# A change to a kernel

A Trainium2 kernel in raw Bass. Each change is traced through the code before it is run; then its result is given, and at the end why.

## The inputs

From the reference program:

~~~python
D_MODEL = 1024
BATCH = 1
SEQ = 512
DEPTH = 2
CHUNK = 64
N_MIXERS = 2
N_A = (DEPTH + 1) // 2
N_B = DEPTH // 2
D_RNN = D_MODEL
RG_BLOCKS = 4
RG_BW = D_RNN // RG_BLOCKS
CONV_W = 4
RG_C = 8.0
SB_HEADS = 16
SB_HEAD_DIM = D_MODEL // SB_HEADS
Q_BLOCK = 128
D_FF = int(math.ceil(8 * D_MODEL / 3 / 256) * 256)
RMS_EPS = 1e-6
DEPTH_2 = 1
GRID_W = 64
HEAD_DIM = 64
NA_HEADS = 8
NA_KH_MAX = 8
NA_KW = 16
NA_QBLK = 16
NA_BAND = 2 * NA_KW
NA_W = NA_HEADS * HEAD_DIM
GQA_HEADS = 8
GQA_KV_HEADS = 2
GQA_QBLK = 128
ROPE_THETA = 10000.0
GQA_Q_W = GQA_HEADS * HEAD_DIM
GQA_KV_W = GQA_KV_HEADS * HEAD_DIM
MEM_TOKENS = 256
MEM_HEADS = 4
MEM_HEAD_DIM = 128
MEM_W = MEM_HEADS * MEM_HEAD_DIM
N_BRANCH = 3
BRANCH_WIDTH = 512
GATE_W = N_BRANCH * D_MODEL
IN_W = 3 * NA_W + GQA_Q_W + 2 * GQA_KV_W + MEM_W + GATE_W
N_EXPERTS = 16
EC_CAPACITY_FACTOR = 2
D_FF_EXPERT = 1024
LN_EPS = 1e-5
DN_ALPHA = (2 * DEPTH_2) ** 0.25
DN_BETA = (8 * DEPTH_2) ** -0.25
NEG_INF = -1e30
def setup_inputs(seed=0):
    out = dict(first_inputs(seed))
    for name, value in second_inputs(seed + 1).items():
        if name != "x":
            out[name + "_2"] = value
    return out
def setup_inputs(seed=0):
    import zlib
    import numpy as np
    out = dict(_drawn_inputs(seed))
    spreads = {}
    factors = {'norm_mix_g': 2.92,
     'a_b_r': 8.0,
     'a_b_i': 8.0,
     'b_gate_2': 8.0,
     'na_rpb_2': 29.273,
     'gqa_q_gain_2': 8.0,
     'gqa_k_gain_2': 8.0,
     'ln2_b_2': 2.75}
    for name, (base, spread) in spreads.items():
        noise = np.random.default_rng([zlib.crc32(name.encode()), seed]).standard_normal(out[name].shape)
        drawn = base * np.exp(spread * noise) if base else spread * noise
        out[name] = __import__('jax').numpy.asarray(drawn.astype(out[name].dtype))
    for name, factor in factors.items():
        out[name] = (out[name] * factor).astype(out[name].dtype)
    return out
~~~

## The kernel

This version passes the check below. Parts that the changes do not touch are left out, as marked.

~~~python
import math
from collections import namedtuple
from contextlib import ExitStack
import numpy as np
import concourse.bass as bass
from concourse import mybir
F = mybir.dt.float32
R = mybir.dt.float32r
B16 = mybir.dt.bfloat16
ALU = mybir.AluOpType
ACT = mybir.ActivationFunctionType
AX = mybir.AxisListType
T = 512
D = 1024
DC = 8
FF = 2816
FH = 11
ALPHA = 2.0 ** 0.25
RMS_EPS = 1e-6
LN_EPS = 1e-5
NRAW = 6
NLATE = 4
NSPL = 3
AHEAD = 2
NE = 16
CAP = 64
NEARLY = 10
NRING = 16
HALVED = (0, 1, 2)
SPARE = ((4, 23), (0, 39), (1, 39))
NBACK = 4
NGATE = 5
NWARM = 21
VEC = {}
# ... lines 35 to 40 left out
NVEC = _at
CST = {}
# ... lines 43 to 47 left out
NCST = _at
NORMS = (("gmix", 0), ("gffn", 0), ("gmix", 8), ("gffn", 8), ("gfin", 0))
OFF = (0, 512, 1024, 896)
WID = (512, 384, 256, 128)
BAND = (0, 8, 24, 32)
class Signal:
    def __init__(self, sem, known, step=1):
        self.sem, self.known, self.step, self.n, self.at = sem, known, step, 0, {}
    def did(self, *event):
        self.n += self.step
        self.at[event] = self.n
        return self.sem, self.step
    def also(self, *event):
        self.at[event] = self.n
    def __call__(self, *event):
        return self.sem, self.known[event] if self.known is not None else 1
Group = namedtuple("Group", "units total n rhs fresh k0")
Part = namedtuple("Part", "u first tiles ends")
class Order:
    def __init__(self):
        self.steps, self.units, self.groups = [], [], {}
        self.bank, self.before = {}, {}
        self.free, self.freed = list(range(8)), {}
        self.rounded = set()
    def add(self, *step):
        self.steps.append(step)
    def claim(self, *key):
        b = self.free.pop(0)
        self.bank[key], self.before[key] = b, self.freed.get(b)
    def release(self, key, signal, *event):
        b = self.bank[key]
        assert b not in self.free
        self.freed[b] = (signal, event)
        self.free.append(b)
    def only(self, *which):
        self.free = list(which)
    def unit(self, name, idx, tiles):
        self.units.append((name, idx, tiles))
        return len(self.units) - 1
    def group(self, key, units, rhs, fresh=False, n=T, k0=0):
        parts = [u if isinstance(u, Part) else Part(self.unit(*u), 0, u[2], True) for u in units]
        self.groups[key] = Group(parts, sum(p.tiles for p in parts), n, rhs, fresh, k0)
        self.claim(*key)
    def tiles(self, key, k0, k1):
        g, k = self.groups[key], 0
        for p in g.units:
            a, b = max(k, k0), min(k + p.tiles, k1)
            if a < b:
                if a == k and p.first == 0:
                    self.add("split_low" if p.u + AHEAD in self.rounded else "split", p.u + AHEAD)
                self.add("mm", key, a, b)
            k += p.tiles
    def lin(self, key, units, rhs, fresh=False, n=T, k0=0):
        self.group(key, units, rhs, fresh, n, k0)
        self.tiles(key, 0, self.groups[key].total)
    def lin_steps(self, key, units, rhs, done, fresh=False, n=T, size=4):
        self.group(key, units, rhs, fresh, n)
        total = self.groups[key].total
        for k in range(0, total, size):
            self.tiles(key, k, min(k + size, total))
            if k + size >= total:
                done()
            yield
    def last(self, key):
        return "g", *key
def step(gen, n=1):
    for _ in range(n):
        if gen is not None:
            next(gen, None)
def finish(gen):
    for _ in gen:
        pass
def rglru_order(o):
    def x(c):
        o.lin(("x", c), [("win", (8 + c,), 8)], "h")
    def x_scaled(c):
        o.add("x_scaled", c)
        o.release(("x", c), "scaled", "x", c)
    def gates(n):
        u = len(o.units)
        o.units.append(("wri", (n,), 8))
        o.add("split", u + AHEAD)
        for p in range(2):
            for w in range(2):
                o.claim("ri", n, p, w)
        o.add("gates", n, u)
    def sigmoid(n, p, w):
        o.add("sigmoid", n, p, w)
        o.release(("ri", n, p, w), "gate", "ri", n, p, w)
    def sigmoids(n):
        for p in range(2):
            for w in range(2):
                sigmoid(n, p, w)
    def gt(c):
        o.lin(("gt", c), [("win", (c,), 8)], "h")
    def gelu_in(c):
        o.add("gelu_in", c // 2, c % 2)
        o.release(("gt", c), "scaled", "gt", c)
    def scan(n):
        o.add("gelu", n)
        o.add("scan", n)
    def out(c, last):
        key = ("out", 0, c, "last") if last else ("out", 0, c)
        add_x(o, key, c)
        if last or c > 3:
            o.add("high", 1, c)
            o.add("low", 1, c)
# ... lines 155 to 157 left out
    halves = [("win", (8, slice(None), slice(4 * i, 4 * i + 4)), 4) for i in range(2)]
    o.group(("x", 0), halves, "h", True)
    for c in range(DC):
        o.add("high", 0, c)
        o.add("low", 0, c)
        if c < 2:
            o.add("split", c)
    o.tiles(("x", 0), 0, 8)
    o.add("squares")
    x(1)
    o.group(("x", 2), [("win", (10,), 8)], "h")
    o.tiles(("x", 2), 0, 3)
    rest(o, 0)
    o.tiles(("x", 2), 3, 8)
    o.add("lam", 0)
    x_scaled(0)
# ... lines 174 to 200 left out
    for n in range(1, 3):
# ... lines 202 to 217 left out
        if n == 2:
            o.rounded.add(len(o.units) + AHEAD)
            o.add("split_high", len(o.units) + AHEAD)
        o.add("x_high", c + 1)
        o.add("x_low", c + 1)
        o.add("decay", n)
        o.add("decay_in", n, 0)
        gelu_in(2 * n)
        gt(2 * n + 1)
        o.add("decay_in", n, 1)
        o.add("decay_root", n)
        gelu_in(2 * n + 1)
    def out_part(c):
        o.lin(("out", 0, c), [("wout", (c, slice(None), slice(0, 6)), 6)], "y", fresh=c == 0)
    gates(3)
    o.add("gelu", 2)
    gt(6)
    o.add("scan", 2)
    sigmoids(3)
    gt(7)
    o.add("scan_out", 2)
    o.add("decay", 3)
    o.add("decay_in", 3, 0)
    gelu_in(6)
    o.add("decay_in", 3, 1)
    out_part(0)
    o.add("decay_root", 3)
    gelu_in(7)
    out_part(1)
    o.add("gelu", 3)
    out(0, False)
    o.add("scan", 3)
    out_part(2)
    out(1, False)
    o.add("scan_out", 3)
    out_part(3)
    out(2, False)
    out(3, False)
    u = o.unit("wout", (slice(0, 4), slice(None), slice(6, 8)), 8)
    for c in range(4):
        o.lin(("out", 0, c, "last"), [Part(u, 2 * c, 2, c == 3)], "y", fresh=c == 0, k0=6)
        out(c, True)
    for c in range(4, DC):
        o.lin(("out", 0, c), [("wout", (c,), 8)], "y")
        out(c, False)
def rest(o, n):
    o.claim("rs", n)
    o.add("rest", n)
    o.release(("rs", n), "root", "rs", n)
def add_x(o, key, c, mul=1.0):
    o.add("add_x", key, c, mul)
    o.release(key, "xup", *key)
def ffn_order(o, layer, norm):
    for half in range(2):
        for f in range(FH):
            i = half * FH + f
            o.lin(("g", layer, i), [("wg", (layer, i), 8)], "h", fresh=i == 0)
            o.group(("u", layer, i), [("wu", (layer, i), 8)], "h")
            o.tiles(("u", layer, i), 0, 4)
            if i == 0:
                rest(o, norm - 1)
            o.tiles(("u", layer, i), 4, 8)
            o.add("swiglu", layer, half, f)
            o.release(("g", layer, i), "scaled", "g", layer, i)
# ... lines 282 to 290 left out
def sb_order(o):
    def project():
        for c in range(DC):
            for i in range(3):
                def done(c=c, i=i):
                    if c == 0 and i == 0:
                        o.bank[("rs", 2)], o.before[("rs", 2)] = 0, at[0]
                        o.add("rest", 2)
                        at[0] = ("root", ("rs", 2))
                    o.add("qkv", c, i)
                    o.release(("qkv", c, i), "scaled", "qkv", c, i)
# ... lines 302 to 307 left out
        for c in range(0, DC, 2):
            def done(c=c):
                add_x(o, ("out", 1, c), c)
            work = o.lin_steps(("out", 1, c), [("wbo", (c, slice(None), slice(0, DC - 1)), DC - 1)], "o", done,
                               fresh=c == 0, size=2)
            step(work)
# ... lines 314 to 317 left out
    def natural(c):
        o.claim("vn", c)
        o.add("vn", c)
        o.release(("vn", c), "turned", "vn", c)
    def values(c):
        o.claim("val", c)
        o.add("values", c)
        o.add("heads", c)
        o.release(("val", c), "lo", "o", c)
    o.add("sb_consts")
    at = [o.freed.get(b) for b in range(6)]
    o.only(6, 7)
    fill = project()
    step(fill, 13)
    for c in range(DC):
        o.add("scores", c, at if c == 0 else [])
        o.add("stick", c, 0)
        if c:
            values(c - 1)
        o.add("weigh", c, 0)
        step(fill, 4 if c == 0 else 3)
        o.add("stick", c, 1)
        o.add("weigh", c, 1)
        step(fill, 2)
        o.add("turn_w", c, 0)
        step(fill, 3 if c in (0, DC - 1) else 2)
        o.add("turn_w", c, 1)
        step(fill, 3 if c == 0 else 5)
    values(DC - 1)
    finish(fill)
    for b in range(6):
        o.freed[b] = ("soft", ("t", DC - 1, b // 3))
    o.only(0, 1, 2, 3, 4, 5, 6, 7)
    added = []
    def halves():
        while added:
            c = added.pop(0)
            o.add("high", 3, c)
            o.add("low", 3, c)
    for c in range(DC):
        key = ("out", 1, c)
        if c % 4 == 0:
            u = o.unit("wbo", (slice(c, c + 3, 2), slice(None), DC - 1), 2)
        if c % 2:
            o.group(key, [("wbo", (c,), 8)], "o")
            o.tiles(key, 0, 1)
            halves()
            o.tiles(key, 1, 8)
        else:
            key = ("out", 1, c, "last")
            o.lin(key, [Part(u, c % 4 // 2, 1, c % 4 == 2)], "o", fresh=c == 0, k0=DC - 1)
        add_x(o, key, c)
        added.append(c)
    halves()
def mixer2_order(o):
    o.late = len(o.units)
    o.claim("mask")
    o.claim("mask2")
    o.add("m2_consts")
    for n in range(2):
        o.release((("mask",), ("mask2",))[n], "gated", "mask", n)
    obank = {b: o.freed.get(b) for b in (6, 7)}
    o.only(0, 1, 2, 3, 4, 5)
    oring = [0]
    gates = set()
    started = [-1]
    there = set()
    def claim_out(*key):
        b = 6 + oring[0] % 2
        oring[0] += 1
        o.bank[key], o.before[key] = b, obank[b]
    def release_out(key, signal, *event):
        obank[o.bank[key]] = (signal, event)
    def natural(key):
        o.claim(*key)
        o.add("natural", key)
        o.release(key, "turned", *key)
    def gate(g, d, size=4):
        def done():
            o.add("gate2", g, d)
            o.release(("gate", g, d), "scaled", "gate", g, d)
        gates.add((g, d))
        yield from o.lin_steps(("gate", g, d), [("w2", (22 + 8 * g + d,), 8)], "h", done, size=size)
    def branch(g, d, size=4):
        def done():
            o.add("branch", g, d)
            o.release(("br", g, d), "gated", "br", g, d)
        if (g, d) not in gates:
            yield from gate(g, d, size)
        yield from o.lin_steps(("br", g, d), [("wbr", (g, d), 4)], ("yp", g), done, fresh=d == 0, size=size)
    def branches(g, size=4):
        for d in range(DC):
            yield from branch(g, d, size)
    def mem_query(h):
        def done():
            if h == 0:
                rest(o, 4)
                o.claim("floor")
                o.add("floor")
                o.release(("floor",), "roped", "floor")
            started[0] = h
            o.add("qm", h)
            o.release(("qm", h), "scaled", "qm", h)
        yield from o.lin_steps(("qm", h), [("w2", (18 + h,), 8)], "h", done, fresh=h == 0)
    def staged(groups, work, counts, lag=2, then=None, defer=False):
        units = [(g, u) for g in groups for u in range(g["n"])]
        for i in range(len(units) + lag):
            if i < len(units):
                g, u = units[i]
                while u == 0 and not g["there"]():
                    step(work)
                g["score"](u, i % 3)
            step(work, counts[i % len(counts)])
            if then:
                then()
            then = None
            if i >= lag:
                g, u = units[i - lag]
                then = g["turn"](u, (i - lag) % 3)
        if then and lag == 1:
# ... lines 438 to 440 left out
        finish(work)
        if then and not defer:
            then()
        return then
    def rope(name, tile, size=4):
        def done():
            if name == "k":
                o.add("rope_a", name)
                o.release(("rope", name), "scaled", "rope", name)
            else:
                o.add("query", name)
                o.release(("rope", name), "sq", "rope", name)
                o.add("exchange", name)
# ... lines 454 to 483 left out
    for j in range(4):
        u = o.unit("wmkv", (slice(4, 8), slice(None), slice(2 * j, 2 * j + 2)), 8)
        o.add("split", u + AHEAD)
        o.add("mv", j, u)
        if j > 1:
# ... lines 489 to 493 left out
        def score(u, k):
            key = ("ms", h, u)
            o.claim(*key)
            o.add("mem_score", h, u, k)
            o.release(key, "prob", *key)
        def turn(u, k):
            key = ("mt", h, u)
            o.claim(*key)
            o.add("mem_turn", h, u, k)
            o.release(key, "turn", *key)
            def values():
                claim_out("mo", h)
                o.add("mem_values", h)
                release_out(("mo", h), "lo", "b", 8 + h)
            return values if u == 3 else None
        return {"n": 4, "there": lambda: started[0] >= h, "score": score, "turn": turn}
    def values_gq():
        def done():
            o.add("vg")
            o.release(("vg",), "scaled", "vg")
        yield from o.lin_steps(("vg",), [("w2", (17,), 8)], "h", done)
        natural(("vgn",))
# ... lines 516 to 535 left out
        def score(u, k):
            for y in range(2):
                o.claim("gs", c, u, y)
            o.add("gqa_score", c, u)
            for y in range(2):
                o.release(("gs", c, u, y), "prob", "gs", c, u, y)
# ... lines 542 to 547 left out
            def values():
                if u == 1:
                    claim_out("go", c)
                o.add("gqa_values", c, u)
                if u == 3:
                    release_out(("go", c), "lo", "b", 4 + c)
# ... lines 554 to 558 left out
                def done(name=name):
                    o.add(name, c)
                    o.release((name, c), "scaled", name, c)
# ... lines 562 to 571 left out
        def score(u, k):
            for y in range(2):
                o.claim("ns", c, u, y)
            o.add("na_score", c, u)
            for y in range(2):
                o.release(("ns", c, u, y), "masked", "ns", c, u, y)
# ... lines 578 to 585 left out
            def values():
                if u == 0:
                    claim_out("no", c)
                o.add("na_values", c, u)
                if u == 3:
                    release_out(("no", c), "lo", "b", c)
# ... lines 592 to 594 left out
    def gqa_work():
        br = branches(2, 2)
        for c in range(1, 4):
            q = rope(f"q{c}", 12 + c, 2)
            for w in "qqqqbbqbbqbb" if c == 1 else "qqqqbbqbbqbbbb":
                step(q if w == "q" else br)
                yield
        yield from br
        yield from na_pairs[0]["qkv"]()
    def na_work():
        br = branches(1, 2)
        for c in range(1, 4):
            q = na_pairs[c]["qkv"]()
            for w in "qqqqqqqqqqqqbbbbqqbbbbbbbb":
                step(q if w == "q" else br)
                yield
        yield from br
        for d in range(2):
            yield from gate(0, d, 2)
# ... lines 614 to 653 left out
    def turned(tb):
        def run():
            for h in range(2):
                o.claim("xt", tb, h)
            o.add("x_turn", tb)
            o.release(("xt", tb, 0), "xnat", tb)
            o.release(("xt", tb, 1), "route", "xt", tb)
        return run
# ... lines 662 to 707 left out
    def gather(q, d):
        o.claim("ga", q, d)
        o.add("gather", q, d)
        o.release(("ga", q, d), "xs", q, d)
    def scatter(i, *tbs):
        for tb in tbs:
            for h in range(2):
                o.claim("sc", i, tb, h)
                o.add("scatter", i, tb, h)
                o.release(("sc", i, tb, h), "xup", "sc", i, tb, h)
    def back(c):
        if c == 0:
            o.add("ident")
        if c:
            o.claim("xb", c - 1)
            o.add("back_turn", c - 1)
            o.release(("xb", c - 1), "xup", "back", c - 1)
        if c < DC:
            o.claim("xr", c)
            o.add("back", c)
            o.release(("xr", c), "back", c)
    def carry(tb, *halves):
        for h in halves:
            o.claim("fin", tb, h)
            o.add("carry", tb, h)
# ... lines 733 to 777 left out
        def y_out(n):
            o.add("y_out", i, n)
            o.release(("y", i, n), "lo", "y2", i, n)
# ... lines 781 to 795 left out
    def scattered(h, *tbs):
        for tb in tbs:
            o.add("scatter", 7, tb, h)
# ... lines 799 to 816 left out
    def normed(tb):
        o.add("norm", 1, tb)
        o.release(("fin", tb, 0), "lnx", "x", 1, tb)
        if tb % 2 == 0:
            o.release(("fin", tb, 1), "lnx", "x", 1, tb, 1)
        for c in (0, 2):
            if tb % 2 == 0:
                o.claim("ot", tb // 2, c)
            o.add("out_turn", tb, c)
    def right(tb):
        o.add("norm_right", tb)
        o.release(("fin", tb, 1), "ln", "x", 1, tb)
        for c in (4, 6):
            o.claim("ot", tb // 2, c)
            o.add("out_turn", tb - 1, c)
            o.add("out_turn", tb, c)
# ... lines 833 to 842 left out
def whole_order():
    o = Order()
    rglru_order(o)
    ffn_order(o, 0, 2)
    sb_order(o)
    ffn_order(o, 1, 4)
    us = mixer2_order(o)
    o.n_dense = len(o.units)
    experts_order(o, us)
    return o
def program(nc, I, OUT, plan, stop=None):
    o = whole_order()
    S = {}
    with ExitStack() as ctx:
        def sb(name, shape, dt=F, cx=None):
            return (cx or ctx).enter_context(nc.sbuf_tensor(name, shape, dt))
        def signal(name, step=1):
            S[name] = Signal(ctx.enter_context(nc.semaphore("s_" + name)), plan[name] if plan is not None else None, step)
            return S[name]
        PS = ctx.enter_context(nc.psum_tensor("PS", [128, 8, 512], F))
        X = sb("X", [128, DC, T])
        V = sb("V", [128, NVEC])
        C = sb("C", [128, NCST])
        LC = sb("LC", [128, 16])
        WRT = sb("WRT", [128, DC, NE])
        AF = sb("AF", [128, 4 * NE])
        PO = sb("PO", [128, 4 * NE])
        SM = sb("SM", [128, 16])
        PICK = sb("PICK", [128, 16])
        LV = sb("LV", [128, 1])
        dense = ExitStack()
        RS = sb("RS", [128, T], F, dense)
        ST = sb("ST", [128, T], F, dense)
        SQ = sb("SQ", [128, 2, T], F, dense)
        SA = sb("SA", [128, T], F, dense)
        HH = sb("HH", [128, DC, T], R, dense)
        HL = sb("HL", [128, DC, T], R, dense)
        RAW = [sb(f"RAW{i}", [128, 1024], F, dense) for i in range(NLATE)]
# ... lines 881 to 883 left out
        XT = sb("XT", [128, 2, 4, 256], F, dense)
        WH = [sb(f"WH{i}", [128, 1024], R, dense) for i in range(NSPL)]
        WL = [sb(f"WL{i}", [128, 1024], R, dense) for i in range(NSPL)]
        GX = sb("GX", [128, 2, T], F, dense)
# ... lines 888 to 891 left out
        YH = sb("YH", [128, DC, T], R, ph)
        YL = sb("YL", [128, DC, T], R, ph)
        XB = [sb(f"XB{i}", [128, T + 4], F, ph) for i in range(2)]
        XC = [sb(f"XC{i}", [128, T], F, ph) for i in range(4)]
        XCH = [sb(f"XCH{i}", [128, T], R, ph) for i in range(4)]
        XCL = [sb(f"XCL{i}", [128, T], R, ph) for i in range(4)]
        GG = [sb(f"GG{i}", [128, T], F, ph) for i in range(2)]
        RI = [sb(f"RI{i}", [128, 2, T], F, ph) for i in range(2)]
        pa = ExitStack()
        ON = sb("ON", [128, 128], F, pa)
        WM = sb("WM", [128, T], R, pa)
        pa.close()
        TA = [sb(f"TA{i}", [128, 3, T], F, ph) for i in range(2)]
# ... lines 905 to 915 left out
        OH = sb("OH", [128, DC, T], R, ph)
        OL = sb("OL", [128, DC, T], R, ph)
        QK = [sb(f"QK{i}", [128, 3, T], F, ph) for i in range(2)]
        VN = [sb(f"VN{i}", [128, T], F, ph) for i in range(2)]
        ZP = [sb(f"ZP{i}", [128, 1280], F, ph) for i in range(2)]
        WT = [sb(f"WT{i}", [128, 1280], F, ph) for i in range(2)]
        IB = sb("IB", [128, 256], B16, ph)
        ph.close()
        ph = ExitStack()
        YP = [sb(f"YP{i}", [128, 2, 4, T], R, ph) for i in range(2)]
        ACC = sb("ACC", [128, DC, T], F, ph)
        HB = sb("HB", [128, 24], F, ph)
        pa = ExitStack()
        pk = ExitStack()
        AT = sb("AT", [128, 4, T], F, pk)
        pk.close()
        VZ = sb("VZ", [128, 2, T], F, pa)
        KS = sb("KS", [128, 2, T], R, pa)
        pm = ExitStack()
        MKV = sb("MKV", [128, 4, 2, 256], F, pm)
        QM = sb("QM", [128, 2, T], F, pm)
        PM = [sb(f"PM{i}", [128, 256], F, pm) for i in range(3)]
        PT = [sb(f"PT{i}", [128, 2, T], F, pm) for i in range(2)]
# ... lines 939 to 941 left out
        PG = [sb(f"PG{i}", [128, T], F, pg) for i in range(4)]
        pg.close()
        pn = ExitStack()
        BM = [None] * 4
        NV, BI = [None] * 2, [None] * 2
# ... lines 947 to 951 left out
        NB = sb("NB", [128, 4, 256], F, pn)
# ... lines 953 to 957 left out
        GH = sb("GH", [128, DC, T], R, ph)
        GL = sb("GL", [128, DC, T], R, ph)
# ... lines 960 to 963 left out
        XF = sb("XF", [128, 4, D], F, pa)
        pa.close()
        XL = sb("XL", [128, 4, D], R, px)
        early = [sb(f"SL{i}", [128, 2048], F, px) for i in range(3)]
        XH = sb("XH", [128, 4, D], R, px)
        pa = ExitStack()
        WK = sb("WK", [64, 256], F, pa)
        UT = sb("UT", [128, 256], R, pa)
        CH = sb("CH", [128, 8 * NE], R, pa)
        PQ = sb("PQ", [128, 8 * NE], F, pa)
        LT = sb("LT", [128, T], F, pa)
        AP2 = sb("AP2", [128, 2, 2, 32], F, pa)
        T8 = sb("T8", [64, CAP + 1], F, pa)
        TB = sb("TB", [NE, CAP + 1], F, pa)
        TH = sb("TH", [NE, 1], F, pa)
        pa.close()
        XS = sb("XS", [128, DC, 256], F, px)
        PE = sb("PE", [128, 4, 256], R, px)
        HG = [sb("HG", [128, 512], F, px)[:, :], C[:, CST["ones"] + 2048:CST["ones"] + 2560]]
        HT = [t.rearrange("p (c n) -> p c n", n=128) for t in HG]
# ... lines 984 to 991 left out
        YOH = sb("YOH", [128, D], R, px)
        YOL = sb("YOL", [128, D], R, px)
        GT = [sb(f"GT{i}", [128, T], R, px) for i in range(2)]
        SL = early + late + once + x_slots
        assert CST["ones"] + 2560 == NCST and len(early) == NEARLY and len(SL) == NRING + len(SPARE)
        BN = sb("BN", [128, 4, 2, 6], F, px)
        MV = sb("MV", [128, 4, 2], F, px)
        SD = sb("SD", [128, 3, 4], F, px)
        GA = sb("GA", [128, 8], F, px)
        IR = sb("IR", [128, 128], R, px)
# ... lines 1002 to 1012 left out
        wlo, summed, lo, rsv, scaled, conv, xup, turned, stick, smax, masked, gated, roped, route, xs, mul, ln = (
            signal(n) for n in ("wlo", "summed", "lo", "rsv", "scaled", "conv", "xup", "turned", "stick", "smax",
                                "masked", "gated", "roped", "route", "xs", "mul", "ln"))
        sa, pool, acc, xnl, back = (signal(n) for n in ("sa", "pool", "acc", "xnl", "back"))
        def vec(n, i=0):
            return V[:, VEC[n] + i:VEC[n] + i + 1]
        def cst(n, a=0, w=128):
            return C[:, CST[n] + a:CST[n] + a + w]
        ident, ones, bones, anti = cst("ident"), cst("ones"), cst("bones"), cst("anti")
        MF = AT[:, :, :].rearrange("p a (b n) -> p (a b) n", n=256)
        MMH = YP[1][:, 0, :, :].rearrange("p a (b n) -> p (a b) n", n=256)
        MML = YP[1][:, 1, :, :].rearrange("p a (b n) -> p (a b) n", n=256)
        NQ = [AT[:, 2 - 2 * i:4 - 2 * i, :] for i in range(2)]
        VG, Z = VZ[:, 0, :], VZ[:, 1, :]
        VC = GX[:, 0, :]
        FLOOR = PO[:, 0:8]
        RQ = {f"q{c}": AF[:, 8 * (c % 2):8 * (c % 2) + 8] for c in range(4)}
        ROPE = {"k": (KS[:, 0, :], KS[:, 1, :])}
        for c in range(4):
            ROPE[f"q{c}"] = YP[1][:, 0, c, :], YP[1][:, 1, c, :]
        BEFORE = {"q0": "k", "q1": "q0", "q2": "q1", "q3": "q2"}
        NT = [t[:, :].rearrange("p (j n) -> p j n", n=128) for t in (ST, SA)]
        units, nu = o.units, len(o.units)
        raw_of = [u % NRAW if u < o.late else (u - o.late) % NLATE for u in range(nu)]
        user = [max((v for v in range(u) if raw_of[v] == raw_of[u]), default=None) for u in range(nu)]
        def rows(tb, h):
            return X[:, 4 * h:4 * h + 4, 128 * tb:128 * tb + 128]
        def bank(*key):
            return PS[:, o.bank[key], :]
        def by_row(t):
            return t.rearrange("p (r c i) -> p r c i", r=8, c=4)
        def by_column(t):
            return t.rearrange("p (c n) -> p c n", c=4)[:, :, ::-1].rearrange("p c (r i) -> p r c i", i=16)
        def window(cb, t):
            return t.rearrange("p (r w) -> p r w", r=8)[:, :, BAND[cb]:BAND[cb] + 32]
        def heads_bank(h):
            return PS[:, 3 * h:3 * h + 3, :].rearrange("p a b -> p (a b)")
        def freed(*key):
            name, event = o.before[key]
            return S[name](*event)
# ... lines 1053 to 1067 left out
        where.update((i, j) for j, i in enumerate(ring))
# ... lines 1069 to 1076 left out
        def slot(i):
            return where[i]
        def sp_program(e):
# ... lines 1080 to 1095 left out
            for n, i in enumerate(issue):
                j, src = slot(i), loads[i]
                if n == 0:
                    e.wait_ge(*lin(*o.last(("br", 0, DC - 1))))
                elif n == 7:
                    e.wait_ge(*lo("g", DC - 1))
# ... lines 1102 to 1126 left out
                else:
                    dst = SL[j][:, :].rearrange("p (e f n) -> p e f n", e=2, f=2)
                    e.dma_start(dst[:, 0], src[0]).then_inc(*d_slot[j].did(i, "first"))
                    e.dma_start(dst[:, 1], src[1]).then_inc(*d_slot[j].did(i))
            for half, c in ((0, 2), (0, 0), (0, 6), (0, 4), (1, 2), (1, 6)):
# ... lines 1132 to 1136 left out
        def pool_program(e):
# ... lines 1138 to 1141 left out
            for kind, *a in o.steps:
# ... lines 1143 to 1156 left out
                elif kind == "m2_consts":
                    e.wait_ge(*xup("d", 1, 1, DC - 1))
                    e.dma_start(MF, I["mem"]).then_inc(*d_mem.did())
                elif kind == "na_bias":
# ... lines 1161 to 1197 left out
        def pool_norm(e, n, c):
            e.wait_ge(*sq(n, c))
            if c == 0:
                e.tensor_copy(SA[:, :], SQ[:, 0, :]).then_inc(*sa.did(n, 0))
            else:
                e.wait_ge(*sa(n, c - 1))
                e.tensor_tensor(SA[:, :], SA[:, :], SQ[:, c % 2, :], ALU.add).then_inc(*sa.did(n, c))
        def x_ready(e, n, c):
            if n == 0:
                e.wait_ge(*d_x[c]())
            else:
                e.wait_ge(*xup(*((None, ("out", 0, c) if c > 3 else ("out", 0, c, "last"), ("d", 0, 1, c), ("out", 1, c) if c % 2 else ("out", 1, c, "last"),
                                  ("d", 1, 1, c))[n])))
        def act_split(e, u):
            n = units[u][2] * 128
            e.wait_ge(*d_raw[raw_of[u]](u))
            if u >= NSPL:
                e.wait_ge(*lin("u", u - NSPL))
            e.activation(WH[u % NSPL][:, 0:n], RAW[raw_of[u]][:, 0:n], ACT.Copy).then_inc(*whs.did("u", u))
        def act_softmax(e, key, P, Sc, k, scale, free):
            if free is not None:
                e.wait_ge(*free)
            e.wait_ge(*smax("m", *key))
            e.activation(P, Sc, ACT.Exp, bias=SM[:, 4 * k + 1:4 * k + 2], scale=scale,
                         accum_out=SM[:, 4 * k + 2:4 * k + 3]).then_inc(*prob.did(*key))
        def act_turn(e, key, dst, n):
            e.wait_ge(*tr(*key))
            e.activation(dst, bank(*key)[:, 0:128 * n].rearrange("p (j q) -> p j q", j=n), ACT.Copy).then_inc(
                *turn.did(*key))
        def act_program(e):
            for c in range(DC):
                e.dma_start(X[:, c, :], I["x"][:, c, :]).then_inc(*d_x[c].did())
            for kind, *a in o.steps:
# ... lines 1231 to 1343 left out
                elif kind == "gate2":
                    g, d = a
                    G = ACC[:, d, :] if g == 2 else GX[:, d % 2, :]
# ... lines 1347 to 1370 left out
                elif kind == "query":
                    name, = a
                    e.wait_ge(*lin(*o.last(("rope", name))))
                    e.wait_ge(*lo("rope", BEFORE[name]))
                    e.activation(Z, bank("rope", name), ACT.Copy, scale=vec("qg")).then_inc(*root.did("raw", name))
# ... lines 1376 to 1441 left out
                elif kind == "norm":
                    n, tb = a
                    e.wait_ge(*ln("shift", n, tb))
                    first = 256 if (n, tb) == (0, 3) else 0
                    if first:
                        e.activation(XF[:, tb, 0:first], bank("mix", tb, 0)[:, 0:first], ACT.Identity,
                                     bias=SD[:, 2, tb:tb + 1], scale=SD[:, 1, tb:tb + 1]).then_inc(*lnx.did("x", n, tb, "half"))
                    e.activation(XF[:, tb, first:512], bank(("mix", "fin")[n], tb, 0)[:, first:512], ACT.Identity,
                                 bias=SD[:, 2, tb:tb + 1], scale=SD[:, 1, tb:tb + 1]).then_inc(*lnx.did("x", n, tb))
                    if n and tb % 2 == 0:
# ... lines 1452 to 1515 left out
                elif kind == "halves":
                    tb, = a
                    for h in range(2):
                        e.wait_ge(*xup("sc", 6, tb, h))
                        e.activation(XH[:, tb, 512 * h:512 * h + 512].rearrange("p (c t) -> p c t", c=4), rows(tb, h),
                                     ACT.Copy).then_inc(*hi.did("sum", tb, h))
# ... lines 1522 to 1533 left out
        def dve_split(e, u):
            n = units[u][2] * 128
            wh, wl, raw = WH[u % NSPL][:, 0:n], WL[u % NSPL][:, 0:n], RAW[raw_of[u]][:, 0:n]
            e.wait_ge(*whs("u", u))
            e.tensor_tensor(wl, raw, wh.bitcast(F), ALU.subtract).then_inc(*wlo.did("u", u))
        def dve_low(e, dst, src, high, *event):
            e.wait_ge(*hi(*event))
            e.tensor_tensor(dst, src, high.bitcast(F), ALU.subtract).then_inc(*lo.did(*event))
        def dve_scaled(e, dst, src, done, event, m=1.0, r=None):
            r = RS[:, 0:T] if r is None else r
            e.wait_ge(*lin(*done))
            if m == 1.0:
                e.tensor_tensor(dst, src, r, ALU.mult).then_inc(*scaled.did(*event))
            else:
                e.scalar_tensor_tensor(out=dst, in0=src, scalar=m, in1=r, op0=ALU.mult, op1=ALU.mult).then_inc(
                    *scaled.did(*event))
        def dve_softmax_max(e, key, Sc, k, scale):
            m, nm = SM[:, 4 * k:4 * k + 1], SM[:, 4 * k + 1:4 * k + 2]
            if Sc is not None:
                e.wait_ge(*att(*key))
                e.tensor_reduce(m, Sc, AX.X, ALU.max).then_inc(*masked.did(*key))
            e.wait_ge(*masked(*key))
            e.tensor_scalar(nm, m, -scale, None, ALU.mult).then_inc(*smax.did("m", *key))
        def dve_softmax_div(e, key, P, k):
            su, ri = SM[:, 4 * k + 2:4 * k + 3], SM[:, 4 * k + 3:4 * k + 4]
            e.wait_ge(*prob(*key))
            e.reciprocal(ri, su).then_inc(*smax.did("r", *key))
            e.wait_ge(*smax("r", *key))
            e.tensor_scalar(P, P, ri, None, ALU.mult).then_inc(*smax.did("p", *key))
        def dve_program(e):
            for kind, *a in o.steps:
                if kind in ("split", "split_low"):
                    u, = a
                    if u < nu:
# ... lines 1568 to 1587 left out
                elif kind == "x_scaled":
                    c, = a
                    if c < 2:
                        e.wait_ge(*pool("pad", c))
                    dve_scaled(e, XB[c % 2][:, 4:T + 4], bank("x", c), o.last(("x", c)), ("x", c))
                elif kind == "taps":
                    c, = a
# ... lines 1595 to 1614 left out
                elif kind == "gelu_in":
                    n, p = a
                    dve_scaled(e, GG[p][:, :], bank("gt", 2 * n + p), o.last(("gt", 2 * n + p)), ("gt", 2 * n + p))
                elif kind == "decay_in":
                    n, p = a
# ... lines 1620 to 1624 left out
                    e.tensor_scalar(u, u, 0.0, None, ALU.max).then_inc(*conv.did("max", n, p))
                elif kind == "scan":
                    n, = a
                    for p in range(2):
                        e.wait_ge(*pool("u", n, p))
                        e.tensor_tensor_scan(TA[p][:, 1, :], TA[p][:, 0, :], TA[p][:, 2, :], 0.0, ALU.mult,
                                             ALU.add).then_inc(*conv.did("h", n, p))
                    for p in range(2):
                        t = TA[p][:, 1, :]
                        e.wait_ge(*conv("h", n, p))
                        e.wait_ge(*gate("gelu", n, p))
                        e.tensor_tensor(t, t, GG[p][:, :], ALU.mult).then_inc(*conv.did("y", n, p))
                elif kind == "scan_out":
                    n, = a
                    for p in range(2):
                        dve_low(e, YL[:, 2 * n + p, :], TA[p][:, 1, :], YH[:, 2 * n + p, :], "y", 2 * n + p)
                elif kind == "add_x":
                    key, c, m = a
                    e.wait_ge(*lin(*o.last(key)))
                    if m == 1.0:
                        e.tensor_tensor(X[:, c, :], X[:, c, :], bank(*key), ALU.add).then_inc(*xup.did(*key))
                    else:
                        e.scalar_tensor_tensor(out=X[:, c, :], in0=bank(*key), scalar=m, in1=X[:, c, :], op0=ALU.mult,
                                               op1=ALU.add).then_inc(*xup.did(*key))
                elif kind == "swiglu":
                    l, half, f = a
                    z, i = f % 2, half * FH + f
                    dve_scaled(e, G1[l][:, z, :], bank("g", l, i), o.last(("g", l, i)), ("g", l, i))
                    dve_scaled(e, U1[l][:, z, :], bank("u", l, i), o.last(("u", l, i)), ("u", l, i))
                    e.wait_ge(*scaled("u", l, i))
                    e.wait_ge(*silu("f", l, i))
                    e.tensor_tensor(U1[l][:, z, :], U1[l][:, z, :], S1[l][:, z, :], ALU.mult).then_inc(*mul.did("f", l, i))
                    dve_low(e, ML[l][:, f, :], U1[l][:, z, :], MH[l][:, f, :], "m", l, half, f)
                elif kind == "sb_consts":
                    e.tensor_copy(IB[:, 0:128], ident).then_inc(*stick.did("ident"))
                    e.tensor_copy(IB[:, 128:256], cst("nmask")).then_inc(*stick.did("consts"))
                elif kind == "qkv":
                    c, i = a
                    dve_scaled(e, QK[c % 2][:, i, :], bank("qkv", c, i), o.last(("qkv", c, i)), ("qkv", c, i),
                               0.125 if i == 0 else 1.0)
                elif kind == "vn":
# ... lines 1666 to 1709 left out
                elif kind == "final_x":
# ... lines 1711 to 1713 left out
                    e.scalar_tensor_tensor(out=X[:, c, :], in0=X[:, c, :], scalar=LC[:, c:c + 1], in1=RS[:, :],
                                           op0=ALU.mult, op1=ALU.mult).then_inc(*xup.did("final", c))
                elif kind == "qm":
                    h, = a
                    if h >= 2:
                        e.wait_ge(*att("ms", h - 2, 3))
                    dve_scaled(e, QM[:, h % 2, :], bank("qm", h), o.last(("qm", h)), ("qm", h))
                elif kind == "mem_halves":
                    for c in range(DC):
                        dve_low(e, MML[:, c, :], MF[:, c, :], MMH[:, c, :], "mem", c)
                elif kind == "mk":
                    h, = a
                    e.wait_ge(*lin(*o.last(("mk", h))))
                    e.tensor_copy(MKV[:, h, 0, :], bank("mk", h)[:, 0:256]).then_inc(*scaled.did("mk", h))
                elif kind == "mv_out":
# ... lines 1729 to 1740 left out
                elif kind == "gate2":
                    g, d = a
                    G = ACC[:, d, :] if g == 2 else GX[:, d % 2, :]
                    if g == 1 and d >= 2:
                        e.wait_ge(*acc(1, d - 2))
                    elif g == 0 and d < 2:
                        e.wait_ge(*acc(1, d + 6))
                    dve_scaled(e, G, bank("gate", g, d), o.last(("gate", g, d)), ("gate", g, d))
                elif kind == "branch":
                    g, d = a
                    G = ACC[:, d, :] if g == 2 else GX[:, d % 2, :]
                    e.wait_ge(*gate("g", g, d))
                    e.wait_ge(*lin(*o.last(("br", g, d))))
                    e.scalar_tensor_tensor(out=G, in0=G, scalar=1.0, in1=bank("br", g, d), op0=ALU.add,
                                           op1=ALU.mult).then_inc(*gated.did("br", g, d))
# ... lines 1756 to 1772 left out
                elif kind == "vg":
                    dve_scaled(e, VC, bank("vg"), o.last(("vg",)), ("vg",))
                elif kind == "rope_a":
                    name, = a
                    dve_scaled(e, Z, bank("rope", name), o.last(("rope", name)), ("rope", name))
                elif kind == "rope_b":
                    name, = a
# ... lines 1780 to 1808 left out
                elif kind == "gqa_score":
# ... lines 1810 to 1825 left out
                    for y in range(2):
                        P = PG[2 * (u % 2) + y][:, :]
# ... lines 1828 to 1833 left out
                elif kind == "nq":
                    c, = a
                    e.wait_ge(*(att("ns", c - 2, 3) if c >= 2 else att("gs", 3, 3) if c == 0 else att("go", 3, 3)))
                    dve_scaled(e, by_column(NQ[c % 2][:, 0, :]), by_row(bank("nq", c)), o.last(("nq", c)), ("nq", c),
                               r=by_row(RS[:, :]))
                elif kind == "nk":
                    c, = a
                    dve_scaled(e, NQ[c % 2][:, 1, :], bank("nk", c), o.last(("nk", c)), ("nk", c), 0.125)
                elif kind == "nv":
                    c, = a
                    if c:
                        e.wait_ge(*tr("nvn", c - 1, 1))
                    e.wait_ge(*lin(*o.last(("nv", c))))
                    for cb in range(4):
                        e.tensor_tensor(NB[:, cb, :].rearrange("p (r w) -> p r w", r=8), window(cb, bank("nv", c)),
# ... lines 1849 to 1880 left out
                elif kind == "norm":
# ... lines 1882 to 1888 left out
                    if n == 0:
                        e.wait_ge(*ln("shift", 0, tb))
                        first = 256 if tb == 3 else 0
                        if first:
                            e.tensor_scalar(XF[:, tb, 512:512 + first], bank("mix", tb, 1)[:, 0:first], r, SD[:, 2, tb:tb + 1],
# ... lines 1894 to 2005 left out
                elif kind == "back_turn":
                    c, = a
                    e.wait_ge(*tr("xb", c))
                    e.tensor_tensor(X[:, c, :], X[:, c, :], bank("xb", c), ALU.add).then_inc(*xup.did("back", c))
                elif kind == "scatter" and a[0] < 7:
                    i, tb, h = a
                    y, new = rows(tb, h), bank("sc", i, tb, h).rearrange("p (c t) -> p c t", c=4)
                    e.wait_ge(*ex("sc", i, tb, h))
                    if i == NBACK - 1 and tb + h == 0:
                        e.wait_ge(*xup("back", DC - 1))
                    if i == 0:
                        e.tensor_copy(y, new).then_inc(*xup.did("sc", i, tb, h))
                    else:
                        e.tensor_tensor(y, y, new, ALU.add).then_inc(*xup.did("sc", i, tb, h))
                elif kind == "y_out":
                    i, n = a
# ... lines 2022 to 2090 left out
        def pe_turn(e, key, parts):
            for j, src in enumerate(parts):
                m = e.transpose(bank(*key)[:, 128 * j:128 * j + 128], src, ident)
                if j == len(parts) - 1:
                    m.then_inc(*tr.did(*key))
        def pe_program(e):
            for kind, *a in o.steps:
# ... lines 2098 to 2318 left out
                elif kind == "residual":
                    for tb in range(4):
                        for h in range(2):
                            if o.before["mix", tb, h]:
                                e.wait_ge(*freed("mix", tb, h))
                            for c in range(4):
                                if tb == 0:
                                    e.wait_ge(*xup("final", 4 * h + c))
                                e.matmul(bank("mix", tb, h)[:, 128 * c:128 * c + 128], rows(tb, h)[:, c, :], ident,
                                         start=c == 0, stop=False, is_transpose=True, skip_group_check=True)
# ... lines 2329 to 2571 left out
def _consts():
    c = np.zeros((128, NCST), np.float32)
    i = np.arange(128)
    def put(n, a):
        c[:, CST[n]:CST[n] + a.shape[1]] = a
# ... lines 2577 to 2600 left out
    put("iota", np.tile(np.arange(1, 65, dtype=np.float32), (128, 1)))
    return c
def _tiles(w):
    k, n = w.shape
    return np.ascontiguousarray(w.reshape(k // 128, 128, n // 128, 128).transpose(2, 1, 0, 3))
# ... lines 2606 to 2609 left out
    def put(n, v):
        vec[:, VEC[n]:VEC[n] + v.shape[1]] = v
# ... lines 2612 to 2653 left out
        "wbo": _tiles(f["b_w_out"][0]),
# ... lines 2655 to 2663 left out
def _build(nc, arrays, plan, stop=None):
    aps = {n: nc.dram_tensor(f"in_{n}_dram", a.shape, mybir.dt.from_np(a.dtype), kind="ExternalInput").ap()
           for n, a in arrays.items()}
    out = nc.dram_tensor("out_dram", (DC, 128, T), F, kind="ExternalOutput").ap()
    return program(nc, aps, out, plan, stop)
def kernel(**inputs):
    import concourse.bacc as _bacc
    from concourse.bass_utils import run_bass_kernel_spmd as _run
    arrays = _layout(inputs)
    plan = _build(_bacc.Bacc("TRN2", target_bir_lowering=False, num_devices=1), arrays, None)
    nc = _bacc.Bacc("TRN2", target_bir_lowering=False, num_devices=1)
    _build(nc, arrays, plan)
    r = _run(nc, [{f"in_{n}_dram": a for n, a in arrays.items()}], core_ids=[0])
    got = r.results[0]["out_dram"]
    return np.ascontiguousarray(got.reshape(D, T).T)[None]
~~~

## The check

Each version is built for the chip and then run in the instruction-level simulator with its race detector on. The run must end, and the outputs must be finite and agree with the reference within bounds. A version can fail by a data race, a semaphore race, a deadlock, NaN or inf, wrong values, a read of memory that it has not written, or a refusal by the build. The simulator fills memory that was never written with NaN and refuses most reads of bytes that still belong to an earlier tile. The race detector takes semaphore waits and drains, with what follows from them, as order. Queue order serves between TensorE's matmuls and transposes, except in the row-tile case below; on another engine it does not order a compute instruction's write after an earlier compute instruction's read, whatever the distance. It also counts as data races, when nothing orders them, two engines on one PSUM bank and 32-partition quadrant, reads included; two matmuls from different row tiles of one tiling mode into one bank and quadrant; and two Pool instructions in which different Q7 cores both read or both write the same 16 partitions, the cores being counted from each operand's start partition. A wait on an engine's compute instruction covers its earlier compute instructions. Most reads of SBUF or PSUM bytes last written under another tensor's name are refused, padding included.

## Change 1, to the kernel above

~~~diff
--- before.py
+++ after.py
@@ -68,7 +68,7 @@
         self.steps, self.units, self.groups = [], [], {}
         self.bank, self.before = {}, {}
         self.free, self.freed = list(range(8)), {}
-        self.rounded = set()
+        self.rounded, self.parted = set(), set()
     def add(self, *step):
         self.steps.append(step)
     def claim(self, *key):
@@ -93,7 +93,7 @@
         for p in g.units:
             a, b = max(k, k0), min(k + p.tiles, k1)
             if a < b:
-                if a == k and p.first == 0:
+                if a == k and p.first == 0 and p.u + AHEAD not in self.parted:
                     self.add("split_low" if p.u + AHEAD in self.rounded else "split", p.u + AHEAD)
                 self.add("mm", key, a, b)
             k += p.tiles
@@ -236,6 +236,9 @@
     sigmoids(3)
     gt(7)
     o.add("scan_out", 2)
+    u = len(o.units) + AHEAD
+    o.parted.add(u)
+    o.add("split", u)
     o.add("decay", 3)
     o.add("decay_in", 3, 0)
     gelu_in(6)
@@ -245,14 +248,12 @@
     gelu_in(7)
     out_part(1)
     o.add("gelu", 3)
-    out(0, False)
     o.add("scan", 3)
     out_part(2)
-    out(1, False)
     o.add("scan_out", 3)
     out_part(3)
-    out(2, False)
-    out(3, False)
+    for c in range(4):
+        out(c, False)
     u = o.unit("wout", (slice(0, 4), slice(None), slice(6, 8)), 8)
     for c in range(4):
         o.lin(("out", 0, c, "last"), [Part(u, 2 * c, 2, c == 3)], "y", fresh=c == 0, k0=6)
@@ -335,10 +336,10 @@
         if c:
             values(c - 1)
         o.add("weigh", c, 0)
-        step(fill, 4 if c == 0 else 3)
+        step(fill, 3)
         o.add("stick", c, 1)
         o.add("weigh", c, 1)
-        step(fill, 2)
+        step(fill, 3 if c == 0 else 2)
         o.add("turn_w", c, 0)
         step(fill, 3 if c in (0, DC - 1) else 2)
         o.add("turn_w", c, 1)
@@ -358,7 +359,13 @@
         key = ("out", 1, c)
         if c % 4 == 0:
             u = o.unit("wbo", (slice(c, c + 3, 2), slice(None), DC - 1), 2)
-        if c % 2:
+        if c == DC - 1:
+            o.group(key, [("wbo", (c,), 8)], "o")
+            u = len(o.units) - 1 + AHEAD
+            o.parted.add(u)
+            o.add("split_high", u)
+            o.tiles(key, 0, 8)
+        elif c % 2:
             o.group(key, [("wbo", (c,), 8)], "o")
             o.tiles(key, 0, 1)
             halves()
@@ -369,6 +376,7 @@
         add_x(o, key, c)
         added.append(c)
     halves()
+    o.add("split_low", u)
 def mixer2_order(o):
     o.late = len(o.units)
     o.claim("mask")
@@ -1640,6 +1648,8 @@
                         dve_low(e, YL[:, 2 * n + p, :], TA[p][:, 1, :], YH[:, 2 * n + p, :], "y", 2 * n + p)
                 elif kind == "add_x":
                     key, c, m = a
+                    if key == ("out", 0, c, "last"):
+                        e.wait_ge(*xup("out", 0, c))
                     e.wait_ge(*lin(*o.last(key)))
                     if m == 1.0:
                         e.tensor_tensor(X[:, c, :], X[:, c, :], bank(*key), ALU.add).then_inc(*xup.did(*key))
~~~

### Trace

1. The diff, hunk by hunk.
- `Order.__init__`: new Python set `parted`.
- `tiles`: no automatic split step when `p.u + AHEAD` is in `parted`.
- `rglru_order`, after `scan_out 2`: an early `split` of `len(o.units) + AHEAD`. Touches RAW, WH/WL slots and `whs`/`wlo`.
- `rglru_order`, tail: `out(0..3, False)` now all stand behind `out_part(3)`. Touches PSUM claims, X[:, 0:4] and `xup`.
- `sb_order` fill: for c = 0 the counts 4, 2 become 3, 3.
- `sb_order` c = 7: `split_high` before the tiles, no `halves()` inside; `split_low` after the last `halves()`.
- DVE `add_x`: new wait on `xup("out", 0, c)` for the "last" keys.

2. Early split in `rglru_order`. Let gt(7) have unit N-1; then `len(o.units)` is N, the unit `out_part(0)` creates next, and the added step splits N+2. When `out_part(0)` runs `tiles` with `p.u = N`, N+2 is in `parted`, so no second split appears. `out_part(1)` still emits N+3, `out_part(2)` N+4 and `out_part(3)` N+5: each unit is split once and in ascending order.
Is the slot free? NSPL is 3, so N+2 shares its slot with N-1. `act_split` does `e.wait_ge(*lin("u", u - NSPL))`, which is gt(7), and gt(7) stands earlier in the steps. The DVE's WL write waits on `whs("u", u)`, so it follows as well. The DVE's read of the old WH precedes its `wlo`, which the PE needs before it can use WL. Slot closed.

3. Can that earlier wait deadlock? ACT now stops after `scan_out 2` until gt(7) ends. gt(7) needs its split, emitted two units earlier, and a bank whose release is an earlier step. Every event concerned lies before the added step in the one shared order, so no cycle forms. Can N+2 collide with the `rounded` unit? That one was L+2 at n = 2. At least gt(5), gates(3), gt(6) and gt(7) come after, so N is at least L+4 and N+2 at least L+6. The units are distinct.

4. Banks under the moved `out` calls. `free` is a FIFO. Pushes were gt7, out0, out1, out2, out3, interleaved with pops for out0..out3; both sequences keep their own order. At `out_part(3)` the four ri banks are back after `sigmoids(3)`, and gt6 and gt7 are released by `gelu_in`. Four banks are held and four free, so no pop meets an empty list. With a FIFO, equal push and pop orders give equal banks, hence also the same `before` events and no later shift. The fixed banks 0 to 5 of `sb_order` are untouched.

5. What order did the old `out(0)` give the DVE ahead of `scan 3`? `scan 3` writes `TA[p][:, 1, :]`, which `scan_out 2` reads on the same DVE in `dve_low(..., TA[p][:, 1, :], ...)`. Queue order does not order that write after the read, and the old `wait_ge(*lin(*o.last(key)))` for out0 did: that matmul consumes YL tiles 0 to 5, so the PE must have waited for `lo("y", 5)`. With `out(0)` moved, is the write still ordered? `out_part(1)` stands before `scan 3` and emits split N+3. ACT waits `lin("u", N)`, the end of `out_part(0)`; the DVE then waits `whs("u", N+3)`. The chain is `dve_low` → `lo` → PE unit N → ACT → DVE `scan 3`. pe_tiles is left out, but a read of YL cannot precede its write. Order kept.

6. The relocated split N+2 also removes a `whs` wait between `decay_in(3, 1)` and `gelu_in(7)`. `gelu_in(7)` overwrites GG[1], which the DVE multiply of `scan 2` read. In `scan_out 2`, `dve_low` waits on `hi("y", 5)`. ACT's copy behind it reads the product, so it follows `conv("y", 2, 1)`. GG[1] is safe without the moved split. `gelu_in(6)` stood before the old split anyway. `scan_out 3` keeps its own `hi` waits; the moved `out(1)` is not needed there.

7. X[:, c, :] for c = 0..3. `out(c, False)` and later `out(c, True)` both read and write it on the DVE. The Trainium skill's Vector page warns that back-to-back DVE instructions without a semaphore can read stale data. The added `e.wait_ge(*xup("out", 0, c))` precedes the second add. Its key test matches only four-element layer 0 keys; layer 1 "last" keys differ in the second entry. The awaited increment is an earlier DVE instruction, so its own queue cannot lock. `high 1` and `low 1` still come only after the last add.

8. Fill counts. For c = 0 the sums are 13+3+3+3+3 = 25 now and 13+4+2+3+3 = 25 before, so from c = 1 every position is unchanged. Only step 17 moves, behind `stick(0, 1)` and `weigh(0, 1)`. Does either need it? The scores stand after step 13 and read head pair 0, projected at the front of the generator; step 17 carries later projection work. No `values` claim falls inside c = 0, so the claims on banks 6 and 7 keep their order. Any QK overwrite behind `scores 0` waits on `lin` of a projection that ends after it; matmuls complete in program order per the skill's TensorE page, so going later only strengthens it. Could `stick(0, 1)` lose an order it took from step 17? The stick body is left out. The printed steps show 13 earlier steps whose DVE waits already follow the previous FFN through `rest 2`, which covers the reuse of ZP and WT space. Nothing printed ties `stick(0, 1)` to step 17.

9. c = 7 in `sb_order`. Units: A serves c = 0 and 2, B c = 1, C c = 3, D c = 4 and 6, E c = 5, F c = 7. The code gives u = F+2, the second FFN unit `wu(1, 0)`. Slot: F+2-3 = E, finished at c = 5, so ACT's wait is met. `tiles(key, 0, 8)` skips the split since F+2 is in `parted`. Variable `u` last receives F+2, so the final `split_low` names the right unit. ACT writes WH once and the DVE writes WL once. Both kinds already form a pair in `rglru_order`.

10. Order after that: `split_low(F+2)` precedes FFN's first `tiles`, which emits split F+3, so `whs` and `wlo` remain ascending. Unit F+1 was split at c = 5 and waits on D, ended at c = 6; the PE can run c = 6 because eight banks rotate. Chunk 6 stays in `added`; after `add_x(7)` the last `halves()` emits `high`/`low` for 6 and then 7, so HH and HL are complete before `lin(("g", 1, 0))`. `add_x(7)` waits only on PE unit F, split at c = 4. No cycle.

11. Weighing. No claim order changes, each unit is split once, and each removed DVE wait traced above has a printed substitute or is not needed. The riskiest access is the `scan 3` write over `TA[p][:, 1, :]`, closed by split N+3 waiting on `lin("u", N)` before `scan 3`. Residual doubt lies in the unprinted stick and decay bodies. The forecast is a pass.

Verdict before the run: it passes the check (chance of passing: 88 in 100).

### Result

The version passed the check. It also gave the right result on a Trainium2 chip.

## Why change 1 passed

A near version failed with a data race:

~~~text
RaceCondition: Single-core race (core 0)
READ(X) without proper synchronization with prior op WRITE(X) which is DVE instruction #135, but this READ is only synchronized with DVE instructions through #133.
Prior Instruction I-3901 : DVE TensorTensor wait:S[s_lin]>=34 out=[dt.float32@X_set:[[4096, 128], [1, 512]]] in=[dt.float32@X_set:[[4096, 128], [1, 512]], dt.float32@PS_set+512:[[4096, 128], [1, 512]]] op=AluOpType.add  update:S[s_xup]++1
Current Instruction I-3911 : DVE TensorTensor wait:S[s_lin]>=38 out=[dt.float32@X_set:[[4096, 128], [1, 512]]] in=[dt.float32@X_set:[[4096, 128], [1, 512]], dt.float32@PS_set+3072:[[4096, 128], [1, 512]]] op=AluOpType.add  update:S[s_xup]++1
~~~

From that version to this one:

~~~diff
--- before.py
+++ after.py
@@ -1649,4 +1649,6 @@
                 elif kind == "add_x":
                     key, c, m = a
+                    if key == ("out", 0, c, "last"):
+                        e.wait_ge(*xup("out", 0, c))
                     e.wait_ge(*lin(*o.last(key)))
                     if m == 1.0:
~~~

The place most likely to break is `X[:, 0, :]`, which `out(0, False)` and then `out(0, True)` read and write on the DVE. The checker lets a DVE instruction read an earlier one's result only through a wait or a drain. The Trainium skill's Vector page agrees: it measured stale same-engine reads without a semaphore.

Before the change, `out(0, False)` stood ahead of `scan_out` 3. The last matmul needs YL chunks 6 and 7 from that step, so its `lin` wait reached a DVE instruction behind the first add. The change moves `out(0, False)` behind `out_part(3)`, so that chain stops short of the add.

The near version lacks only `e.wait_ge(*xup("out", 0, c))`. Its message shows I-3901 adding into X from `PS_set+512`, and I-3911 reading the same X at offset 0 (chunk 0) after only `S[s_lin]>=38`. I-3901 is DVE #135, and the wait covers DVE only through #133. The added wait closes this.

Chunks 1 to 3 have another chain: `low` 1, 0 waits for a `high` copy that `x_ready` puts behind `xup("out", 0, 0, "last")`. That add is behind all four first adds.

The trace in hindsight. The forecast was right. Step 7 decided it: it found the two DVE adds on one X chunk and the added `xup` wait between them, which the near run shows to be needed. It did not work out that only chunk 0 had lost its order.

Step 10 is false in one detail: `added` holds chunks 5 and 6 when c = 7 begins, so the last `halves()` emits `high`/`low` for 5, 6 and 7, not for 6 and 7 alone. Its conclusion stands, since all three still come before `lin(("g", 1, 0))`. Step 11 ranked the `scan 3` write as riskiest; the near run broke at the X add instead.

Step 8 rested on the left-out project and stick bodies, and partly on a guess about `rest 2`. Step 5 leaned on the left-out PE operand waits, and step 6 on the left-out ACT copy behind `hi("y", 5)`. The pass settles these doubts for the checker.

To carry over. When a read-modify-write on the DVE is moved past the step whose output feeds the next update's matmul, check whether that matmul's wait still covers the first update; if it does not and no other chain does, an own wait or an explicit drain is needed.
